# A change to a kernel

A Trainium2 kernel in Tile. Each change is traced through the code before it is run; then its result is given, and at the end why.

## The inputs

From the reference program:

~~~python
D_MODEL = 2048
BATCH = 1
SEQ = 1024
DEPTH = 1
D_MIX = D_MODEL
RET_HEAD_DIM = 128
RET_HEADS = (D_MIX // 2) // RET_HEAD_DIM
RET_WIDTH = RET_HEADS * RET_HEAD_DIM
RET_CHUNK = 128
RET_THETA = 10000.0
RET_DECAY_BASE = 5
GN_EPS = 1e-5
ATT_HEAD_DIM = 128
ATT_HEADS = (D_MIX - RET_WIDTH) // ATT_HEAD_DIM
ATT_KV_HEADS = 2
ATT_WIDTH = ATT_HEADS * ATT_HEAD_DIM
ATT_KV_WIDTH = ATT_KV_HEADS * ATT_HEAD_DIM
WINDOW = 128
ATT_BLOCK = 128
ROPE_THETA = 500000.0
ROPE_DIMS = ATT_HEAD_DIM // 4
NORM_EPS = 1e-6
MASK_VALUE = -1e30
D_IN_PROJ = 4 * RET_WIDTH + 2 * ATT_WIDTH + 2 * ATT_KV_WIDTH
kernel_name = "hybrid_retention_window_gqa_block"
_drawn_inputs = setup_inputs
def setup_inputs(seed: int = 0) -> dict:
    key = jax.random.key(seed)
    ks = jax.random.split(key, 10)
    x = jax.random.normal(ks[0], (BATCH, SEQ, D_MODEL), jnp.float32)
    w_in = jax.random.normal(ks[1], (DEPTH, D_MODEL, D_IN_PROJ), jnp.float32) * (D_MODEL ** -0.5)
    w_out = jax.random.normal(ks[2], (DEPTH, D_MIX, D_MODEL), jnp.float32) * (D_MIX ** -0.5)
    norm_w = 1.0 + 0.01 * jax.random.normal(ks[3], (DEPTH, D_MODEL), jnp.float32)
    exps = RET_DECAY_BASE + jnp.arange(RET_HEADS, dtype=jnp.float32)
    base_logit = jnp.log(2.0 ** exps - 1.0)
    decay_fwd = base_logit[None] + 0.01 * jax.random.normal(ks[4], (DEPTH, RET_HEADS), jnp.float32)
    decay_bwd = base_logit[None] + 0.01 * jax.random.normal(ks[5], (DEPTH, RET_HEADS), jnp.float32)
    gn_w = 1.0 + 0.01 * jax.random.normal(ks[6], (DEPTH, RET_WIDTH), jnp.float32)
    gn_b = 0.01 * jax.random.normal(ks[7], (DEPTH, RET_WIDTH), jnp.float32)
    sink = jax.random.normal(ks[8], (DEPTH, ATT_HEADS), jnp.float32)
    final_norm_w = 1.0 + 0.01 * jax.random.normal(ks[9], (D_MODEL,), jnp.float32)
    return {"x": x, "w_in": w_in, "w_out": w_out, "norm_w": norm_w,
            "decay_fwd": decay_fwd, "decay_bwd": decay_bwd, "gn_w": gn_w, "gn_b": gn_b,
            "sink": sink, "final_norm_w": final_norm_w}
def setup_inputs(seed=0):
    import zlib
    import numpy as np
    out = dict(_drawn_inputs(seed))
    spreads = {}
    factors = {'norm_w': 7.269, 'gn_w': 8.0, 'gn_b': 8.0, 'sink': 8.0, 'final_norm_w': 5.569}
    for name, (base, spread) in spreads.items():
        noise = np.random.default_rng([zlib.crc32(name.encode()), seed]).standard_normal(out[name].shape)
        drawn = base * np.exp(spread * noise) if base else spread * noise
        out[name] = __import__('jax').numpy.asarray(drawn.astype(out[name].dtype))
    for name, factor in factors.items():
        out[name] = (out[name] * factor).astype(out[name].dtype)
    return out
~~~

## The kernel

This version passes the check below. Parts that the changes do not touch are left out, as marked.

~~~python
from collections import deque
from contextlib import ExitStack
from functools import partial
import concourse.bass as bass
import concourse.tile as tile
from concourse import mybir
from concourse.masks import make_identity
from concourse._compat import with_exitstack
F32 = mybir.dt.float32
F32R = mybir.dt.float32r
BF16 = mybir.dt.bfloat16
AF = mybir.ActivationFunctionType
# ... lines 13 to 15 left out
DRAM = bass.MemoryType.DRAM
P = 128
S = 1024
D = 2048
KT = D // P
NT = S // P
HALF = 512
RH = 8
AH = 8
KVH = 2
GN_EPS = 1e-5
NORM_EPS = 1e-6
SCALE = float(P) ** -0.5
# ... lines 29 to 45 stand in the diff
    ctx: ExitStack,
    tc: tile.TileContext,
    x, w_in, w_out, norm_w, decay_fwd, decay_bwd, gn_w, gn_b, sink, final_norm_w,
    rot_r, rot_a, dist_f, dist_b, steps, band,
    out,
):
    nc = tc.nc
    x, w_in, w_out, out = x[0], w_in[0], w_out[0], out[0]
    const = ctx.enter_context(tc.tile_pool(name="const", bufs=1))
    dram = ctx.enter_context(tc.tile_pool(name="dram", bufs=1, space=DRAM))
    psp = ctx.enter_context(tc.tile_pool(name="psp", bufs=4, space=PSUM))
    def right(name):
        return tc.tile_pool(name=name, bufs=1, reuse_waits="tile", side="right")
    def pj():
        return psp.tile([P, HALF], F32, name="pj", tag="pj", bufs=4)
    def ax():
        return psp.tile([P, HALF], F32, name="ax", tag="ax", bufs=4)
    def low(dst, src, high):
        nc.vector.tensor_tensor(out=dst, in0=src, in1=high.bitcast(F32), op=ALU.subtract)
    def split(dst_h, dst_l, src):
        nc.scalar.copy(out=dst_h, in_=src)
        low(dst_l, src, dst_h)
    def add(dst, a, b):
        nc.vector.tensor_tensor(out=dst, in0=a, in1=b, op=ALU.add)
    def sub(dst, a, b):
        nc.vector.tensor_tensor(out=dst, in0=a, in1=b, op=ALU.subtract)
    def mm3(po, aH, aL, bH, bL, first=True, last=True, **kw):
        nc.tensor.matmul(po, aH, bH, start=first, stop=False, **kw)
        nc.tensor.matmul(po, aH, bL, start=False, stop=False, **kw)
        nc.tensor.matmul(po, aL, bH, start=False, stop=last, **kw)
    def blk(i, n=1):
        return slice(i * P, (i + n) * P)
    def half(i):
        return slice(i * HALF, (i + 1) * HALF)
    def chunks(t):
        return t.rearrange("p (c e) -> p c e", e=P)
    ctx.enter_context(tc.manual_schedule(engines={mybir.EngineType.PE}))
    jobs = []
    def start(job):
        if next(job, True) is None:
            jobs.append(job)
    def tick():
        jobs[:] = [j for j in jobs if next(j, True) is None]
    def idle(n):
        for _ in range(n):
            yield
    def together(*parts):
        parts = list(parts)
        while parts:
            parts = [p for p in parts if next(p, True) is None]
            yield
# ... lines 97 to 112 stand in the diff
    def ct():
        return wp.tile([P, HALF], F32, name="ct", tag="ct", bufs=8)
    def operand(src):
# ... lines 116 to 142 stand in the diff
        put(1, b11)
        yield
        put(2, b21)
        yield
        t1, t2 = tmp(), tmp()
        sub(t1, b12, b11)
        sub(t2, b22, t1)
        put(6, t2)
        yield
        put(5, t1)
        yield
        sub(b12, b22, b12)
        put(7, b12)
        yield
        put(3, b22)
        yield
        sub(t2, b21, t2)
        put(4, t2)
# ... lines 161 to 174 stand in the diff
            if i == 4:
                store(1, 0, t)
            else:
                held[i, a] = t
        else:
# ... lines 180 to 192 stand in the diff
                held = {}
                for i in PRODUCTS:
                    prepare()
# ... lines 196 to 201 stand in the diff
                                k == 0 and i in (1, 2, 5), k == M - 1, skip_group_check=True)
# ... lines 203 to 222 stand in the diff
        t = combp.tile([P, 2, D], F32, name="xt", tag=f"c{i}")
# ... lines 224 to 325 stand in the diff
            for t in range(4):
                nc.tensor.transpose(pt[:, blk(t)], src[:, blk(b * 4 + t)], ident)
# ... lines 328 to 333 stand in the diff
        while clock[0] < max(since[b] for b in blocks) + 8:
            yield
    def attention():
        with right("att") as att:
            bnd = att.tile([P, 3 * P], F32, name="bnd")
            nc.sync.dma_start(out=bnd, in_=band)
            snk = att.tile([P, AH], F32, name="snk")
            nc.sync.dma_start(out=snk, in_=sink.to_broadcast([P, AH]))
# ... lines 342 to 356 left out
            def heads(i):
# ... lines 358 to 361 left out
                st = {}
                def window(n):
                    return max(n - 1, 0), min(n + 2, NT)
                def queries(n):
                    st["q", n] = qH, qL = [att.tile([P, 2, P], F32R, name="qb" + c, bufs=2) for c in "HL"]
                    split(qH, qL, q[:, :, blk(n)])
                def scores(n):
# ... lines 369 to 372 left out
                    for h in range(2):
                        sp = ax()
                        mm3(sp[:, 0:w], qH[:, h], qL[:, h], kH[:, lo * P:hi * P], kL[:, lo * P:hi * P])
                        st["s", n, h] = s = att.tile([P, 3 * P + 1], F32, name="s", bufs=4)
# ... lines 377 to 386 left out
                def turn(n):
                    lo, hi = window(n)
                    st["p", n] = pH, pL = [att.tile([P, 3, 2, P], F32R, name="p" + c) for c in "HL"]
                    for h in range(2):
                        s, pt = st.pop(("s", n, h)), ax()
                        for j in range(hi - lo):
                            nc.tensor.transpose(pt[:, blk(j)], s[:, blk(j)], ident)
                        split(pH[:, 0:hi - lo, h], pL[:, 0:hi - lo, h], chunks(pt[:, 0:(hi - lo) * P]))
                def values(n):
# ... lines 396 to 399 left out
                    po = st["po"].rearrange("p (n h e) -> p n h e", n=2, h=2)
# ... lines 401 to 410 left out
                for n in range(NT + 2):
# ... lines 412 to 416 left out
                    if 1 <= n <= NT:
                        turn(n - 1)
                    yield
                    if n + 1 < NT:
                        queries(n + 1)
                    yield
            yield from needs("akv")
            yield from rotate_att(att, (T_AK, T_AK + 1))
            yield from needs("aq0")
# ... lines 426 to 434 stand in the diff
            yield from heads(6)
        yield from retention()
    def retention():
        with right("ret") as ret:
            H2 = 2 * RH
            small = {n: ret.tile([P, H2], F32, name=n) for n in ("dec", "lg", "au", "az", "aq", "qd", "kd", "cd")}
# ... lines 441 to 457 left out
            for n in (17, 15, 13, 11, 9, 7, 5, 3, 1):
                nc.vector.tensor_tensor(out=lg, in0=lg, in1=aq, op=ALU.mult)
                nc.vector.tensor_scalar(out=lg, in0=lg, scalar1=1.0 / n, scalar2=None, op0=ALU.add)
            nc.vector.tensor_tensor(out=lg, in0=lg, in1=az, op=ALU.mult)
            nc.vector.tensor_scalar(out=dec, in0=dec, scalar1=0.0, scalar2=None, op0=ALU.min)
            nc.vector.scalar_tensor_tensor(out=lg, in0=lg, scalar=-2.0, in1=dec, op0=ALU.mult, op1=ALU.add)
            nc.scalar.activation(out=qd[:, 0:RH], in_=lg[:, 0:RH], func=AF.Exp, scale=stp[:, 0:1])
            nc.scalar.activation(out=qd[:, RH:H2], in_=lg[:, RH:H2], func=AF.Exp, scale=stp[:, 1:2])
            nc.scalar.activation(out=kd[:, 0:RH], in_=lg[:, 0:RH], func=AF.Exp, scale=stp[:, 2:3])
# ... lines 467 to 478 stand in the diff
                nc.vector.tensor_scalar(out=dT, in0=dT, scalar1=SCALE, scalar2=None, op0=ALU.mult)
                yield from idle(4)
                v = ret.tile([P, NT, P], F32, name="v_tok")
# ... lines 482 to 487 stand in the diff
                    yield
# ... lines 489 to 495 stand in the diff
                    kvp = ax()
                    todo = []
                    for i in range(i0, min(i0 + 2, NT - 1)):
                        for d in range(2):
                            c, to = (NT - 1 - i, NT - 2 - i) if d else (i, i + 1)
# ... lines 501 to 506 stand in the diff
                        if i == 0:
                            nc.vector.tensor_copy(out=cur[:, d], in_=p)
                        else:
                            nc.vector.scalar_tensor_tensor(out=cur[:, d], in0=prev[:, d], scalar=cd[:, d * RH + h:d * RH + h + 1],
                                                           in1=p, op0=ALU.mult, op1=ALU.add)
# ... lines 512 to 533 stand in the diff
                        yy = y[:, c0 + a0:c0 + a1]
                        nc.vector.scalar_tensor_tensor(
# ... lines 536 to 685 stand in the diff
            c = half(g)
            nc.vector.tensor_tensor(out=r[:, c], in0=po, in1=r[:, c], op=ALU.add)
            junk = op.tile([P, HALF], BF16, name="junk", bufs=1)
            nc.scalar.activation(out=junk, in_=r[:, c], func=AF.Square, accum_out=ssq[:, t, g:g + 1])
            if g == LG - 1:
                part[t] = op.tile([P, 1], F32, name="part", bufs=8)
                nc.vector.tensor_reduce(out=part[t], in_=ssq[:, t, 0:LG], axis=AX.X, op=ALU.add)
# ... lines 693 to 695 left out
        def finish(r, t):
            rows = blk(t)
            rs = op.tile([P, 1], F32, name="rs", bufs=2)
            nc.vector.tensor_scalar(out=rs, in0=ssq[:, t, LG:GROUPS], scalar1=part[t], scalar2=1.0 / D, op0=ALU.add, op1=ALU.mult)
            nc.gpsimd.tensor_tensor(out=rs, in0=rs, in1=neg_half[:, 0:1], op=ALU.pow)
            q = [half(g) for g in range(GROUPS)]
            nc.vector.tensor_scalar(out=r[:, q[0]], in0=r[:, q[0]], scalar1=rs, scalar2=None, op0=ALU.mult)
            nc.vector.scalar_tensor_tensor(out=r[:, q[3]], in0=r[:, q[3]], scalar=rs, in1=fw[:, q[3]], op0=ALU.mult, op1=ALU.mult)
            for c in q[1:3]:
                nc.scalar.mul(r[:, c], r[:, c], rs)
            for c in q if t == NT - 1 else (slice(0, D),):
# ... lines 707 to 713 stand in the diff
            def early(g, kk):
                if late and kk % 3 == 1:
# ... lines 716 to 725 stand in the diff
                else:
                    load_r(0)
                for t in range(4):
                    residual(po[t], rt[t], 4 * hf + t, g)
                    if g == LG:
                        late.append(partial(finish, rt[t], 4 * hf + t))
        load_r(LG)
# ... lines 733 to 739 stand in the diff
    import numpy as np
    f32 = np.float32
    def angles(half, theta):
        inv = (np.float64(theta) ** (-np.arange(half) / half)).astype(f32)
        a = (inv[:, None] * np.arange(S, dtype=f32)[None, :]).astype(np.float64)
        return np.cos(a).astype(f32), np.sin(a).astype(f32)
    def rotation(half, theta):
# ... lines 747 to 762 left out
def kernel(**inputs):
# ... lines 764 to 772 left out
    for name, v in given.items():
        a = _np.ascontiguousarray(v)
        arrays[f"in_{name}_dram"] = a
        args.append(nc.dram_tensor(f"in_{name}_dram", a.shape, _mybir.dt.from_np(a.dtype), kind="ExternalInput").ap())
    for i, (shape, dtype) in enumerate(_OUTS):
        dt = _mybir.dt.from_np(_np.dtype(dtype))
        args.append(nc.dram_tensor(f"out_{i}_dram", shape, dt, kind="ExternalOutput").ap())
# ... lines 780 to 783 left out
~~~

## The check

Each version is built for the chip and then run in the instruction-level simulator with its race detector on. The run must end, and the outputs must be finite and agree with the reference within bounds. A version can fail by a data race, a semaphore race, a deadlock, NaN or inf, wrong values, a read of memory that it has not written, or a refusal by the build. The simulator fills memory that was never written with NaN and refuses most reads of bytes that still belong to an earlier tile. Tile gives a tile its slot at its first write; tiles of one tag take their slots in the order in which the code first writes them, while other ready work may be reordered; a deadlock over slots is found when the kernel is built.

## Change 1, to the kernel above

~~~diff
--- before.py
+++ after.py
@@ -29,17 +29,14 @@
 M = 4
 PRODUCTS = (1, 2, 6, 5, 7, 3, 4)
 ON_X = (1, 6, 7, 4)
-LAST_PART = KT // 2
 BLOCKS = {
     "akv": 5120, "aq0": 4096, "aq1": 4608, "ag0": 5632, "ag1": 6144,
     "rk0": 1024, "rk1": 1536, "rq0": 0, "rq1": 512, "rv0": 2048, "rv1": 2560, "rg0": 3072, "rg1": 3584,
 }
 T_RQ, T_RK, T_RV, T_RG, T_AQ, T_AK, T_AV, T_AG = 0, 8, 16, 24, 32, 40, 42, 44
-PHASES = (
-    (0, ("akv", "aq0", "aq1", "rk0", "rq0", "rv0")),
-    (1, ("akv", "aq0", "aq1", "rk0", "rq0", "rv0", "rk1", "rq1", "rv1", "ag0", "ag1", "rg0", "rg1")),
-    (0, ("rk1", "rq1", "rv1", "ag0", "ag1", "rg0", "rg1")),
-)
+QKV = ("akv", "aq0", "aq1", "rk0", "rq0", "rv0", "rk1", "rq1", "rv1")
+GATES = ("ag0", "ag1", "rg0", "rg1")
+PHASES = ((0, QKV), (1, QKV + GATES), (0, GATES))
 AHEAD = 2
 @with_exitstack
 def hybrid_layer_kernel(
@@ -97,16 +94,15 @@
     pr = [dram.tile([P, S], F32, name=f"pr{i}") for i in range(52)]
     mix = [dram.tile([P, S], F32, name=f"mix{i}") for i in range(KT)]
     kept = [{i: dram.tile([P, 2, M, HALF], F32R, name=f"kept{k}_{i}") for i in PRODUCTS} for k in range(2)]
-    h_scr = [dram.tile([P, M, S], F32, name=f"h_scr{s}") for s in range(2)]
     ident = const.tile([P, P], F32, name="ident")
     make_identity(nc, ident)
-    vec_t = const.tile([P, 2 * RH], F32, name="vec_t")
-    gw, gb = vec_t[:, 0:RH], vec_t[:, RH:]
+    vec_t = const.tile([P, KT + 2 * RH], F32, name="vec_t")
+    nw, gw, gb = vec_t[:, 0:KT], vec_t[:, KT:KT + RH], vec_t[:, KT + RH:]
+    rms = const.tile([P, NT], F32, name="rms")
     neg_half = const.tile([P, NT], F32, name="neg_half")
     nc.vector.memset(neg_half, -0.5)
-    strassen = ExitStack()
-    combp = strassen.enter_context(tc.tile_pool(name="comb", bufs=1))
-    wp = strassen.enter_context(tc.tile_pool(name="wp", bufs=1))
+    combp = ctx.enter_context(tc.tile_pool(name="comb", bufs=1))
+    wp = ctx.enter_context(tc.tile_pool(name="wp", bufs=1))
     w_v = w_in.rearrange("(k p) c -> p k c", p=P)
     def comb_tile(i):
         return combp.tile([P, 2, M, HALF], F32R, name=f"c{i}", tag=f"c{i}")
@@ -116,27 +112,41 @@
         wH, wL = (wp.tile([P, M, 2 * P], F32R, name=n, tag=n, bufs=AHEAD) for n in ("wH", "wL"))
         split(wH, wL, src)
         return wH, wL
+    def quarter(part, b, n, k):
+        t = wp.tile([P, M, 2 * P], F32, name=f"a{n}{k}", tag=f"a{n}{k}")
+        k0, c0 = (2 * part + k - 1) * M, BLOCKS[b] + 2 * P * (n - 1)
+        nc.sync.dma_start(out=t, in_=w_v[:, k0:k0 + M, c0:c0 + 2 * P])
+        return t
+    QUARTERS = ((1, 1), (1, 2), (2, 1), (2, 2))
+    units = [(part, b) for part, blocks in PHASES for b in blocks]
+    w_next = {}
     def operands():
-        for part, blocks in PHASES:
-            for b in blocks:
-                r = []
-                for s in range(2):
-                    r.append(wp.tile([P, M, HALF], F32, name=f"r{s}", tag=f"r{s}"))
-                    k0 = (2 * part + s) * M
-                    nc.sync.dma_start(out=r[s], in_=w_v[:, k0:k0 + M, BLOCKS[b]:BLOCKS[b] + HALF])
-                (a11, a21), (a12, a22) = ((t[:, :, 0:2 * P], t[:, :, 2 * P:]) for t in r)
-                yield operand(a11)
-                yield operand(a12)
-                s2 = wp.tile([P, M, 2 * P], F32, name="s2", tag="s2")
-                sub(a11, a11, a21)
-                sub(s2, a22, a11)
-                yield operand(s2)
-                add(a21, a21, a22)
-                yield operand(a21)
-                yield operand(a11)
-                sub(a12, a12, s2)
-                yield operand(a12)
-                yield operand(a22)
+        for u in range(len(units)):
+            a = dict(w_next)
+            def then(n, k):
+                if u + 1 < len(units):
+                    w_next[n, k] = quarter(*units[u + 1], n, k)
+            a11, a12, a21, a22 = (a[q] for q in QUARTERS)
+            yield operand(a11)
+            yield operand(a12)
+            s2 = wp.tile([P, M, 2 * P], F32, name="s2", tag="s2")
+            sub(a11, a11, a21)
+            sub(s2, a22, a11)
+            yield operand(s2)
+            add(a21, a21, a22)
+            op = operand(a21)
+            then(2, 1)
+            yield op
+            op = operand(a11)
+            then(1, 1)
+            yield op
+            sub(a12, a12, s2)
+            op = operand(a12)
+            then(1, 2)
+            yield op
+            op = operand(a22)
+            then(2, 2)
+            yield op
     def combine(b11, b12, b21, b22, tmp, sink):
         def put(i, src):
             split(*sink(i), src)
@@ -161,14 +171,17 @@
         yield
     done, seen = set(), set()
     comb = {}
-    def evict(b, i, a, bank, held):
-        first = b not in seen
-        def store(n, m, t):
-            dst = pr[BLOCKS[b] // P + 2 * n + a][:, half(m)]
+    stores = []
+    def flush():
+        for first, dst, t in stores:
             if first:
                 nc.sync.dma_start(out=dst, in_=t)
             else:
                 nc.gpsimd.dma_start(out=dst, in_=t, accum_op=ALU.add)
+        stores.clear()
+    def evict(b, i, a, bank, held):
+        def store(n, m, t):
+            stores.append((b not in seen, pr[BLOCKS[b] // P + 2 * n + a][:, half(m)], t))
         if i in (1, 6, 5, 4):
             t = ct()
             nc.scalar.copy(out=t, in_=bank)
@@ -180,13 +193,11 @@
             t = held.pop(({2: 1, 7: 5, 3: 6}[i], a))
             add(t, bank, t)
             store(*{2: (0, 0), 7: (1, 1), 3: (0, 1)}[i], t)
-    def project(on_done):
-        ops, ready = operands(), deque()
-        def prepare():
-            if (op := next(ops, None)) is not None:
-                ready.append(op)
-        for _ in range(AHEAD - 1):
-            prepare()
+    ops, ready = operands(), deque()
+    def prepare():
+        if (op := next(ops, None)) is not None:
+            ready.append(op)
+    def project(on_done, on_free):
         for p, (part, blocks) in enumerate(PHASES):
             for b in blocks:
                 X, Y = [pj(), pj()], [pj(), pj()]
@@ -196,6 +207,8 @@
                     wH, wL = ready.popleft()
                     bank, c = (X if i in ON_X else Y), comb[i]
                     for k in range(M):
+                        if k == M - 1:
+                            flush()
                         for a in range(2):
                             w = blk(a)
                             mm3(bank[a], wH[:, k, w], wL[:, k, w], c[:, 0, k], c[:, 1, k],
@@ -203,20 +216,18 @@
                             if k == M - 1:
                                 evict(b, i, a, bank[a], held)
                         advance()
-                    if b == blocks[-1] and p + 1 < len(PHASES):
-                        comb[i] = comb_tile(i)
-                        for hl in range(2):
-                            nc.gpsimd.dma_start(out=comb[i][:, hl], in_=kept[PHASES[p + 1][0]][i][:, hl])
+                    if b == blocks[-1]:
+                        on_free(p, i)
                 if b in seen:
                     done.add(b)
                 seen.add(b)
                 on_done(p, b)
+        flush()
+    PART = D // 2
     stp_ = ExitStack()
     st = stp_.enter_context(right("st"))
-    for i in PRODUCTS:
-        if i in (1, 2, 6):
-            comb[i] = comb_tile(i)
-    nwb = st.tile([P, D], F32, name="nwb", tag="nwb")
+    for i in (1, 2, 6):
+        comb[i] = comb_tile(i)
     src0 = st.tile([P, 2, M, S], F32, name="src0")
     xt = []
     for i in (5, 7, 3, 4):
@@ -224,102 +235,105 @@
         xt += [t[:, 0], t[:, 1]]
     def load_x(t):
         for c in range(2):
-            c = slice(c * S, (c + 1) * S)
+            c = slice(c * PART, (c + 1) * PART)
             nc.sync.dma_start(out=xt[t][:, c], in_=x[blk(t), c])
     def norm_x(t):
         ss = st.tile([P, 2], F32, name="ss", bufs=4)
         for i in range(2):
-            c = slice(i * S, (i + 1) * S)
+            c = slice(i * PART, (i + 1) * PART)
             junk = wp.tile([P, S], BF16, name="junk", tag="ct", bufs=8)
             if i:
                 nc.vector.tensor_tensor_reduce(out=junk, in0=xt[t][:, c], in1=xt[t][:, c], scale=1.0, scalar=0.0,
                                                op0=ALU.mult, op1=ALU.add, accum_out=ss[:, i:i + 1])
             else:
                 nc.scalar.activation(out=junk, in_=xt[t][:, c], func=AF.Square, accum_out=ss[:, i:i + 1])
-        rs = st.tile([P, 1], F32, name="rs", bufs=4)
+        rs = rms[:, t:t + 1]
         add(rs, ss[:, 0:1], ss[:, 1:2])
         nc.vector.tensor_scalar(out=rs, in0=rs, scalar1=1.0 / D, scalar2=NORM_EPS, op0=ALU.mult, op1=ALU.add)
         nc.gpsimd.tensor_tensor(out=rs, in0=rs, in1=neg_half[:, 0:1], op=ALU.pow)
-        for i in range(2):
-            c = slice(i * S, (i + 1) * S)
-            nc.vector.scalar_tensor_tensor(out=xt[t][:, c], in0=xt[t][:, c], scalar=rs, in1=nwb[:, c],
-                                           op0=ALU.mult, op1=ALU.mult)
-    def turn_x(t, q):
+        nc.vector.tensor_scalar(out=xt[t][:, 0:PART], in0=xt[t][:, 0:PART], scalar1=rs, scalar2=None, op0=ALU.mult)
+    def turn(dst, parts, k):
         pt = ax()
-        for i in range(4):
-            nc.tensor.transpose(pt[:, blk(i)], xt[t][:, blk(4 * q + i)], ident)
-        if q < 2:
-            nc.scalar.copy(out=src0[:, q, :, blk(t)], in_=chunks(pt))
-        else:
-            sg = st.tile([P, M, P], F32, name="sg", bufs=3)
-            nc.scalar.copy(out=sg, in_=chunks(pt))
-            nc.sync.dma_start(out=h_scr[q - 2][:, :, blk(t)], in_=sg)
-    parts = []
-    def rest_of_x():
-        for t in (6, 7):
-            for q in range(4):
-                turn_x(t, q)
-                yield
-        for i in (5, 7, 3, 4):
-            comb[i] = comb_tile(i)
-        for _ in range(5):
-            for p in parts:
-                next(p)
-        stp_.close()
-        start(second_part())
-        for i in PRODUCTS:
-            for hl in range(2):
-                yield from idle(3)
-                nc.sync.dma_start(out=kept[0][i][:, hl].bitcast(F32), in_=comb[i][:, hl].bitcast(F32))
+        for i, part in enumerate(parts):
+            nc.tensor.transpose(pt[:, blk(i)], part, ident)
+        nc.scalar.activation(out=dst, in_=pt, func=AF.Copy, scale=nw[:, k:k + 1])
+    def turn_x(m, k):
+        turn(src0[:, k // M, k % M, half(m)], [xt[4 * m + i][:, blk(k)] for i in range(4)], k)
     def second_part():
+        x2 = x[:, PART:].rearrange("s (h c) -> s h c", h=2)
         with right("k2") as k2:
             for j in range(2):
                 src = k2.tile([P, 2, 2, S], F32, name="src")
-                for s in range(2):
-                    nc.sync.dma_start(out=src[:, s], in_=h_scr[s][:, 2 * j:2 * j + 2])
+                for m in range(2):
+                    xp = []
+                    for t in range(4 * m, 4 * m + 4):
+                        xp.append(k2.tile([P, 2, 2 * P], F32, name="xp", bufs=4))
+                        nc.sync.dma_start(out=xp[-1], in_=x2[blk(t), :, 2 * P * j:2 * P * (j + 1)])
+                        yield
+                    yield from idle(3)
+                    for i in range(4):
+                        nc.vector.tensor_scalar(out=xp[i], in0=xp[i], scalar1=rms[:, 4 * m + i:4 * m + i + 1], scalar2=None, op0=ALU.mult)
+                    yield from idle(3)
+                    for s in range(2):
+                        for i in range(2):
+                            turn(src[:, s, i, half(m)], [xp[t][:, s, blk(i)] for t in range(4)], (2 + s) * M + 2 * j + i)
+                            yield
                 out_of = {}
                 def sink(i):
                     out_of[i] = [k2.tile([P, 2, HALF], F32R, name="sk" + c, bufs=2) for c in "HL"]
                     return out_of[i]
-                yield from idle(6)
+                yield from idle(2)
                 for _ in combine(*(src[:, s, :, half(m)] for s in range(2) for m in range(2)),
                                  lambda: k2.tile([P, 2, HALF], F32, name="tt", bufs=2), sink):
+                    yield from idle(3)
                     for i in list(out_of):
                         for n, t in enumerate(out_of.pop(i)):
                             nc.sync.dma_start(out=kept[1][i][:, n, 2 * j:2 * j + 2].bitcast(F32), in_=t.bitcast(F32))
-                    yield from idle(4)
-    nc.sync.dma_start(out=nwb, in_=norm_w.to_broadcast([P, D]))
+        for i in PRODUCTS:
+            for hl in range(2):
+                yield from idle(5)
+                nc.sync.dma_start(out=kept[0][i][:, hl].bitcast(F32), in_=comb[i][:, hl].bitcast(F32))
+    vec = st.tile([KT + 2 * RH, P], F32, name="vec")
+    for r0, n, src in ((0, KT, norm_w), (KT, RH, gn_w), (KT + RH, RH, gn_b)):
+        nc.sync.dma_start(out=vec[r0:r0 + n, :], in_=src[0].rearrange("(k p) -> k p", p=P))
     for t in range(4):
         load_x(t)
-    vec = st.tile([2 * RH, P], F32, name="vec")
-    for r0, src in ((0, gn_w), (RH, gn_b)):
-        nc.sync.dma_start(out=vec[r0:r0 + RH, :], in_=src[0].rearrange("(k p) -> k p", p=P))
+        if t in (1, 2):
+            w_next[1, t] = quarter(*units[0], 1, t)
+    for t in range(4, NT):
+        load_x(t)
+        if t in (5, 6):
+            w_next[2, t - 4] = quarter(*units[0], 2, t - 4)
     pv = ax()
-    nc.tensor.transpose(pv[:, 0:2 * RH], vec, ident[0:2 * RH, 0:2 * RH])
-    nc.scalar.copy(out=vec_t, in_=pv[:, 0:2 * RH])
-    def rotate(pool, table, rows, partners):
+    nc.tensor.transpose(pv[:, 0:KT + 2 * RH], vec, ident[0:KT + 2 * RH, 0:KT + 2 * RH])
+    nc.scalar.copy(out=vec_t, in_=pv[:, 0:KT + 2 * RH])
+    def rotate(pool, table, sets):
         for m in range(2):
-            xr, xs, cs = (pool.tile([P, HALF], F32, name=n, tag=n) for n in ("rx", "rs", "rt"))
-            for t, of in ((xr, rows), (xs, partners)):
-                n = of[0][2]
-                for i, (c, r, _) in enumerate(of):
-                    nc.sync.dma_start(out=t[i * n:(i + 1) * n], in_=pr[c][r:r + n, half(m)])
-            np_ = rows[0][2] * len(rows)
-            for k, t in ((0, xr), (1, xs)):
-                if k:
-                    cs = pool.tile([P, HALF], F32, name="rt", tag="rt")
-                nc.sync.dma_start(out=cs, in_=table[:, k, half(m)])
-                nc.vector.tensor_tensor(out=t[0:np_], in0=t[0:np_], in1=cs[0:np_], op=ALU.mult)
+            cs = [pool.tile([P, HALF], F32, name=f"rt{k}") for k in range(2)]
+            for k in range(2):
+                nc.sync.dma_start(out=cs[k], in_=table[:, k, half(m)])
+            for of in sets:
+                ts = [pool.tile([P, HALF], F32, name=f"rx{k}") for k in range(2)]
+                for t, runs in zip(ts, of):
+                    n = runs[0][2]
+                    for i, (c, r, _) in enumerate(runs):
+                        nc.sync.dma_start(out=t[i * n:(i + 1) * n], in_=pr[c][r:r + n, half(m)])
+                    yield
+                yield from idle(5)
+                n = of[0][0][2]
+                u = slice(0, n * len(of[0]))
+                for t, f in zip(ts, cs):
+                    nc.vector.tensor_tensor(out=t[u], in0=t[u], in1=f[u], op=ALU.mult)
+                    yield
+                add(ts[0][u], ts[0][u], ts[1][u])
+                yield from idle(2)
+                for i, (c, r, _) in enumerate(of[0]):
+                    nc.sync.dma_start(out=pr[c][r:r + n, half(m)], in_=ts[0][i * n:(i + 1) * n])
                 yield
-            add(xr[0:np_], xr[0:np_], xs[0:np_])
-            n = rows[0][2]
-            for i, (c, r, _) in enumerate(rows):
-                nc.sync.dma_start(out=pr[c][r:r + n, half(m)], in_=xr[i * n:(i + 1) * n])
-            yield
-    def rotate_att(pool, tiles):
-        return rotate(pool, rot_a, [(c, 0, 32) for c in tiles], [(c, r, 16) for c in tiles for r in (16, 0)])
-    def rotate_ret(pool, c):
-        return rotate(pool, rot_r, [(c, 0, P)], [(c, 64, 64), (c, 0, 64)])
+    def rotate_att(pool, *sets):
+        return rotate(pool, rot_a, [([(c, 0, 32) for c in tiles], [(c, r, 16) for c in tiles for r in (16, 0)]) for tiles in sets])
+    def rotate_ret(pool, h):
+        return rotate(pool, rot_r, [([(c, 0, P)], [(c, 64, 64), (c, 0, 64)]) for c in (T_RK + h, T_RQ + h)])
     def transposed(src):
         for b in range(2):
             pt = ax()
@@ -328,6 +342,7 @@
             yield b, pt
     clock = [0]
     since = {}
+    finished = set()
     def needs(*blocks):
         while not all(b in done for b in blocks):
             yield
@@ -426,9 +441,8 @@
             yield from rotate_att(att, range(T_AQ, T_AQ + 4))
             yield from idle(4)
             yield from load_kv(0)
-            yield from heads(0)
             yield from needs("aq1")
-            yield from rotate_att(att, range(T_AQ + 4, T_AQ + 8))
+            yield from together(heads(0), rotate_att(att, range(T_AQ + 4, T_AQ + 8)))
             yield from heads(2)
             yield from load_kv(1)
             yield from heads(4)
@@ -467,12 +481,16 @@
             nc.scalar.activation(out=kd[:, RH:H2], in_=lg[:, RH:H2], func=AF.Exp, scale=stp[:, 3:4])
             nc.scalar.activation(out=cd, in_=lg, func=AF.Exp, scale=stp[:, 4:5])
             nc.vector.tensor_scalar(out=kd, in0=kd, scalar1=SCALE, scalar2=None, op0=ALU.mult)
+            loaded, busy = {}, set()
+            def load(h):
+                loaded[h] = []
+                for c, name, tag in ((T_RV, "vT", "vdq"), (T_RK, "kT", "kT"), (T_RQ, "qT", "qT")):
+                    t = ret.tile([P, S], F32, name=name, tag=tag)
+                    nc.sync.dma_start(out=t, in_=pr[c + h])
+                    loaded[h].append(t)
             def head(h):
-                kT, qT = (ret.tile([P, S], F32, name=n) for n in ("kT", "qT"))
-                vT = ret.tile([P, S], F32, name="vT", tag="vdq")
-                for t, c in ((vT, T_RV), (kT, T_RK), (qT, T_RQ)):
-                    nc.sync.dma_start(out=t, in_=pr[c + h])
-                dT = ret.tile([P, P], F32, name="dT", bufs=2)
+                vT, kT, qT = loaded.pop(h)
+                dT = ret.tile([P, P], F32, name="dT")
                 nc.vector.tensor_scalar(out=dT, in0=df, scalar1=lg[:, h:h + 1], scalar2=None, op0=ALU.mult)
                 nc.vector.scalar_tensor_tensor(out=dT, in0=db, scalar=lg[:, RH + h:RH + h + 1], in1=dT, op0=ALU.mult, op1=ALU.add)
                 nc.scalar.activation(out=dT, in_=dT, func=AF.Exp)
@@ -482,6 +500,19 @@
                 for b, pt in transposed(vT):
                     nc.scalar.copy(out=v[:, 4 * b:4 * b + 4], in_=chunks(pt))
                     yield
+                sds = []
+                for b in range(2):
+                    sc = ax()
+                    for t in range(4):
+                        c = blk(4 * b + t)
+                        nc.tensor.matmul(sc[:, blk(t)], kT[:, c], qT[:, c], start=True, stop=True)
+                    sd = ret.tile([P, 4, P], F32, name="sd", tag="sd", bufs=2)
+                    nc.vector.tensor_tensor(out=sd, in0=chunks(sc),
+                                            in1=dT.rearrange("p (o e) -> p o e", o=1).broadcast_to([P, 4, P]), op=ALU.mult)
+                    sds.append(sd)
+                    yield
+                while busy:
+                    yield
                 k_tok = ret.tile([P, NT, P], F32, name="k_tok", tag="y")
                 for b, pt in transposed(kT):
                     nc.scalar.copy(out=k_tok[:, 4 * b:4 * b + 4], in_=chunks(pt))
@@ -489,7 +520,7 @@
                 vd = ret.tile([P, NT, 2, P], F32, name="vd", tag="vdq")
                 for d in range(2):
                     nc.scalar.mul(vd[:, :, d], v, kd[:, d * RH + h:d * RH + h + 1])
-                yield
+                yield from idle(3)
                 sH, sL = (ret.tile([P, NT, 2, P], F32R, name="s" + c) for c in "HL")
                 prev = None
                 for i0 in range(0, NT - 1, 2):
@@ -501,6 +532,7 @@
                             p = kvp[:, blk(len(todo))]
                             nc.tensor.matmul(p, k_tok[:, c], vd[:, c, d], start=True, stop=True)
                             todo.append((i, d, to, p))
+                    yield
                     for i, d, to, p in todo:
                         if d == 0:
                             cur = ret.tile([P, 2, P], F32, name="st", bufs=2)
@@ -512,22 +544,20 @@
                         split(sH[:, to, d], sL[:, to, d], cur[:, d])
                         if d == 1:
                             prev = cur
-                    yield
-                    yield
+                            yield
                 qhl = ret.tile([P, 2, S], F32R, name="qhl", tag="vdq")
                 qH, qL = qhl[:, 0], qhl[:, 1]
                 split(qH, qL, qT)
                 y = ret.tile([P, NT, P], F32, name="y", tag="y")
                 bn = ret.tile([P, NT, 6], F32, name="bn")
                 mv = ret.tile([P, NT, 2], F32, name="mv")
+                yield from idle(3)
                 def cross(c0):
                     cr = ax().rearrange("p (c d e) -> p c d e", d=2, e=P)
                     for t in range(2):
                         c = c0 + t
                         lo, hi = (1 if c == 0 else 0), (1 if c == NT - 1 else 2)
                         mm3(cr[:, t, lo:hi], qH[:, blk(c)], qL[:, blk(c)], sH[:, c, lo:hi], sL[:, c, lo:hi])
-                    return cr
-                def add_cross(c0, cr):
                     for d in range(2):
                         a0 = 1 if (c0 == 0 and d == 0) else 0
                         a1 = 1 if (c0 == NT - 2 and d == 1) else 2
@@ -536,150 +566,193 @@
                             out=yy, in0=cr[:, a0:a1, d], scalar=qd[:, d * RH + h:d * RH + h + 1], in1=yy,
                             op0=ALU.mult, op1=ALU.add)
                 for b in range(2):
-                    sc = ax()
-                    for t in range(4):
-                        c = blk(4 * b + t)
-                        nc.tensor.matmul(sc[:, blk(t)], kT[:, c], qT[:, c], start=True, stop=True)
-                    sd = ret.tile([P, 4, P], F32, name="sd", tag="sd", bufs=2)
-                    nc.vector.tensor_tensor(out=sd, in0=chunks(sc),
-                                            in1=dT.rearrange("p (o e) -> p o e", o=1).broadcast_to([P, 4, P]), op=ALU.mult)
-                    yield from idle(2)
-                    cr0 = cross(4 * b)
-                    yield
                     yi = ax()
                     for t in range(4):
-                        nc.tensor.matmul(yi[:, blk(t)], sd[:, t], v[:, 4 * b + t], start=True, stop=True)
+                        nc.tensor.matmul(yi[:, blk(t)], sds[b][:, t], v[:, 4 * b + t], start=True, stop=True)
                     nc.scalar.copy(out=y[:, 4 * b:4 * b + 4], in_=chunks(yi))
-                    add_cross(4 * b, cr0)
-                    yield
-                    add_cross(4 * b + 2, cross(4 * b + 2))
-                    for c in range(4 * b, 4 * b + 4):
-                        nc.vector.bn_stats(out=bn[:, c], in_=y[:, c])
-                        nc.vector.bn_aggr(out=mv[:, c], in_=bn[:, c])
-                    yield
+                    yield
+                    for c0 in (4 * b, 4 * b + 2):
+                        cross(c0)
+                        yield
+                if h + 1 < RH:
+                    yield from needs(*(n + str((h + 1) // 4) for n in ("rk", "rq", "rv")))
+                    while h + 1 not in rotated:
+                        yield
+                    load(h + 1)
+                busy.add(h)
+                start(normed(h, y, bn, mv))
+            def normed(h, y, bn, mv):
+                for c in range(NT):
+                    nc.vector.bn_stats(out=bn[:, c], in_=y[:, c])
+                    nc.vector.bn_aggr(out=mv[:, c], in_=bn[:, c])
+                    if c % 4 == 3:
+                        yield
                 rs = ret.tile([P, NT], F32, name="rstd")
                 nc.vector.tensor_scalar(out=rs, in0=mv[:, :, 1], scalar1=GN_EPS, scalar2=None, op0=ALU.add)
                 nc.gpsimd.tensor_tensor(out=rs, in0=rs, in1=neg_half, op=ALU.pow)
+                yield from idle(2)
                 for c in range(NT):
                     nc.vector.tensor_scalar(out=y[:, c], in0=y[:, c], scalar1=mv[:, c, 0:1], scalar2=rs[:, c:c + 1],
                                             op0=ALU.subtract, op1=ALU.mult)
-                yield from idle(4)
+                    if c % 4 == 3:
+                        yield
+                yield from idle(3)
+                outs = []
                 for b, pt in transposed(y.rearrange("p c e -> p (c e)")):
-                    yo = ret.tile([P, HALF], F32, name="yo", tag="sd", bufs=2)
+                    yo = ct()
                     nc.scalar.activation(out=yo, in_=pt, func=AF.Identity, scale=gw[:, h:h + 1], bias=gb[:, h:h + 1])
-                    nc.sync.dma_start(out=mix[h][:, half(b)], in_=yo)
-                    yield
-            yield from needs("rk0", "rq0")
-            yield from rotate_ret(ret, T_RK)
-            yield from rotate_ret(ret, T_RQ)
-            for h in range(RH):
-                yield from needs(*(n + str(h // 4) for n in ("rk", "rq", "rv")))
-                more = []
-                if h + 1 < RH:
-                    n = h + 1
-                    def rotations(n=n):
-                        yield from needs("rk" + str(n // 4), "rq" + str(n // 4))
-                        yield from rotate_ret(ret, T_RK + n)
-                        yield from rotate_ret(ret, T_RQ + n)
-                    more = [rotations()]
-                yield from together(head(h), *more)
+                    outs.append((mix[h][:, half(b)], yo))
+                    yield
+                busy.discard(h)
+                yield
+                for dst, yo in outs:
+                    nc.sync.dma_start(out=dst, in_=yo)
+                finished.add(h)
+            rotated = set()
+            def rotations():
+                for h in range(RH):
+                    yield from needs("rk" + str(h // 4), "rq" + str(h // 4))
+                    yield from rotate_ret(ret, h)
+                    yield from idle(3)
+                    rotated.add(h)
+            turning = rotations()
+            def heads():
+                while 0 not in rotated:
+                    yield
+                yield from needs("rv0")
+                load(0)
+                for h in range(RH):
+                    yield from head(h)
+                while len(finished) < RH:
+                    yield
+            yield from together(heads(), turning)
     def advance():
         clock[0] += 1
         tick()
+    parts = [combine(*(src0[:, s, 2 * j:2 * j + 2, half(m)] for s in range(2) for m in range(2)),
+                     lambda: st.tile([P, 2, HALF], F32, name="tt", bufs=4),
+                     lambda i, j=j: tuple(comb[i][:, hl, 2 * j:2 * j + 2] for hl in range(2))) for j in range(2)]
+    started = []
+    def rest_of_x():
+        yield
+        for t in (6, 7):
+            norm_x(t)
+            yield
+        yield
+        for j in range(2):
+            for s in range(2):
+                for k in range(2):
+                    turn_x(1, s * M + 2 * j + k)
+                if s:
+                    next(parts[j])
+                yield
+        for n in range(4):
+            i = (5, 7, 3, 4)[n]
+            comb[i] = comb_tile(i)
+            for p in parts:
+                next(p)
+                yield
+            if n < 3:
+                yield from idle(2)
+        for p in parts:
+            next(p, None)
+        stp_.close()
+        yield
+        yield from second_part()
+        started.append(True)
     for t in range(4):
         norm_x(t)
-        for q in range(4):
-            turn_x(t, q)
-    late = []
-    def in_nwb():
-        if not late:
-            t = st.tile([P, 2, 2, HALF], F32, name="late", tag="nwb")
-            late.extend((t[:, 0], t[:, 1]))
-        return late.pop()
-    tmps = (lambda: st.tile([P, 2, HALF], F32, name="tt", bufs=2), in_nwb)
-    parts += [combine(*(src0[:, s, 2 * j:2 * j + 2, half(m)] for s in range(2) for m in range(2)),
-                      tmps[j], lambda i, j=j: tuple(comb[i][:, hl, 2 * j:2 * j + 2] for hl in range(2))) for j in range(2)]
-    for _ in range(2):
-        for p in parts:
-            next(p)
-    for t in range(4, 8):
-        load_x(t)
-        norm_x(t)
-        if t < 6:
-            for q in range(4):
-                turn_x(t, q)
+    prepare()
+    for s in range(2):
+        for j in range(2):
+            for k in range(2):
+                turn_x(0, s * M + 2 * j + k)
+            next(parts[j])
+        norm_x(4 + s)
     start(rest_of_x())
+    def on_free(p, i):
+        if p + 1 < len(PHASES):
+            assert started
+            comb[i] = comb_tile(i)
+            for hl in range(2):
+                nc.gpsimd.dma_start(out=comb[i][:, hl], in_=kept[PHASES[p + 1][0]][i][:, hl])
+        else:
+            free_for_y(i)
     def on_done(p, b):
         if b in done:
             since.setdefault(b, clock[0])
         if p == 1 and b == "akv":
             start(attention())
-    project(on_done)
-    strassen.close()
     GROUPS = D // HALF
+    LG = GROUPS - 1
     order = list(range(RH, KT)) + list(range(RH))
-    hpool = ctx.enter_context(tc.tile_pool(name="hpool", bufs=1, reuse_waits="tile"))
-    wop = ctx.enter_context(tc.tile_pool(name="wop", bufs=1, reuse_waits="tile"))
-    fw = wop.tile([P, D], F32, name="fw")
     yt = [{}, {}]
-    def load_part(src, dst):
-        raw = wop.tile([P, HALF], F32, name="w_raw", tag="w_raw", bufs=3)
-        nc.sync.dma_start(out=raw, in_=src)
+    y_free = [[], []]
+    def free_for_y(i):
+        hf = 0 if i in (1, 2, 6, 5) else 1
+        y4 = combp.tile([P, 2, M, HALF], F32R, name="y", tag=f"c{i}")
+        y_free[hf] += [y4[:, :, q] for q in range(M)]
+        if i == 7:
+            start(load_ys(0, RH))
+    def load_ys(hf, n):
+        for _ in range(n):
+            load_y(hf, len(yt[hf]))
+            yield
+    def load_y(hf, kk):
+        t = order[kk]
+        raw = wp.tile([P, 2, HALF], F32, name="yr", tag=("a21", "s2")[kk % 2])
+        o, g = raw[:, 0], raw[:, 1]
+        nc.sync.dma_start(out=o, in_=mix[t][:, half(hf)])
+        nc.sync.dma_start(out=g, in_=pr[T_RG + t if t < RH else T_AG + t - RH][:, half(hf)])
+        nc.scalar.activation(out=g, in_=g, func=AF.Silu)
+        nc.vector.tensor_tensor(out=o, in0=o, in1=g, op=ALU.mult)
+        d = y_free[hf].pop(0)
+        yt[hf][kk] = d[:, 0], d[:, 1]
+        split(d[:, 0], d[:, 1], o)
+    wo_v = w_out.rearrange("(k p) c -> p k c", p=P)
+    def rows(kk, g, dst=None):
+        raw = wp.tile([P, 2, HALF], F32, name="wo", tag=f"a1{1 + len(traced) % 2}")
+        traced.append(raw)
+        nc.sync.dma_start(out=raw, in_=wo_v[:, order[kk]:order[kk] + 2, half(g)])
+        if dst is None:
+            dst = [wp.tile([P, 2, HALF], F32R, name=n, tag=n, bufs=AHEAD) for n in ("wH", "wL")]
         split(*dst, raw)
         return dst
-    def load_rows(src):
-        return load_part(src, [wop.tile([P, HALF], F32R, name=n, tag=n, bufs=4) for n in ("wH", "wL")])
-    def wide(po, left, load, also=lambda kk: None):
-        ws = {}
-        for kk in range(KT):
-            ws[kk] = load(kk)
-            todo = {0: [(0, 0), (0, 1)], 1: [(1, 0), (1, 1), (0, 2), (0, 3), (1, 2), (1, 3)]}.get(kk, [(kk, t) for t in range(4)])
-            for k, t in todo:
-                mm3(po[t], *left(k, t), *ws[k], k == 0, k == KT - 1)
-            advance()
-            also(kk)
-    y4 = {}
-    def slot(dtype, shape, c, kk):
-        if kk % 4 == 0:
-            y4[c] = hpool.tile([P, 4] + shape, dtype, name="slot", tag=f"h{c}{kk // 4}")
-        return y4[c][:, kk % 4]
-    def load_y(hf, kk):
-        t = order[kk]
-        while t < RH and jobs:
-            advance()
-        if hf:
-            raw = [wop.tile([P, HALF], F32, name="y_raw", tag="y_raw", bufs=4) for _ in range(2)]
-        else:
-            raw = slot(F32, [2, HALF], "L", kk)
-            raw = [raw[:, 0], raw[:, 1]]
-        nc.sync.dma_start(out=raw[0], in_=mix[t][:, half(hf)])
-        nc.sync.dma_start(out=raw[1], in_=pr[T_RG + t if t < RH else T_AG + t - RH][:, half(hf)])
-        nc.scalar.activation(out=raw[1], in_=raw[1], func=AF.Silu)
-        nc.vector.tensor_tensor(out=raw[0], in0=raw[0], in1=raw[1], op=ALU.mult)
-        t = slot(F32R, [2, HALF], "HL"[hf], kk)
-        yt[hf][kk] = t[:, 0], t[:, 1]
-        split(t[:, 0], t[:, 1], raw[0])
-    def load_wo(kk, g, resident=False):
-        src = w_out[blk(order[kk]), half(g)]
-        if not resident:
-            return load_rows(src)
-        t = slot(F32R, [2, HALF], "H", kk)
-        return load_part(src, (t[:, 0], t[:, 1]))
-    def left(hf):
-        return lambda kk, t: [a[:, blk(t)] for a in yt[hf][kk]]
+    traced = []
+    groups = [(hf, g) for hf in range(2) for g in range(GROUPS - hf)]
+    def wide_operands():
+        yield from ops_in
+        for hf, g in groups:
+            for kk in range(0, KT, 2):
+                yield rows(kk, g)
+    ops_in = ops
+    ops = wide_operands()
+    project(on_done, on_free)
     def group(hf, g, also=lambda kk: None):
-        def load(kk):
-            if hf == 0 and g == 0:
-                load_y(0, kk)
-            return load_wo(kk, g)
         po = [(pj if g % 2 == 0 else ax)() for t in range(4)]
-        wide(po, left(hf), load, also)
+        for kk in range(0, KT, 2):
+            while hf == g == 0 and kk + 1 not in yt[0]:
+                if len(yt[0]) >= RH and jobs and (len(yt[0]) - RH) not in finished:
+                    advance()
+                else:
+                    load_y(0, len(yt[0]))
+            prepare()
+            wH, wL = ready.popleft()
+            for k, t in ((k, t) for ts in ((0, 1), (2, 3)) for k in range(2) for t in ts):
+                yH, yL = yt[hf][kk + k]
+                mm3(po[t], yH[:, blk(t)], yL[:, blk(t)], wH[:, k], wL[:, k], kk + k == 0, kk + k == KT - 1)
+            for k in range(2):
+                advance()
+                also(kk + k)
         return po
     po = group(0, 0)
     assert not jobs
-    nc.sync.dma_start(out=fw, in_=final_norm_w.rearrange("(o d) -> o d", o=1).to_broadcast([P, D]))
     with right("op") as op:
-        LG = GROUPS - 1
+        fw = op.tile([P, D], F32, name="fw")
+        nc.sync.dma_start(out=fw, in_=final_norm_w.rearrange("(o d) -> o d", o=1).to_broadcast([P, D]))
+        spare = [wp.tile([P, 2, HALF], F32R, name="y", tag=n) for n in ("a22",)]
+        spare += [op.tile([P, 2, HALF], F32R, name="y", tag=f"y{i}") for i in range(3)]
+        y_free[1] += spare
         part = {}
         ssq = op.tile([P, NT, GROUPS], F32, name="ssq")
         def residual(po, r, t, g):
@@ -707,7 +780,7 @@
                 nc.sync.dma_start(out=out[rows, c], in_=r[:, c])
         ws, late = {}, []
         for hf in range(2):
-            rt = [op.tile([P, D], F32, name="r", bufs=6) for t in range(4)]
+            rt = [op.tile([P, D], F32, name="r", bufs=4) for t in range(4)]
             def load_r(g):
                 for t in range(4):
                     nc.sync.dma_start(out=rt[t][:, half(g)], in_=x[blk(4 * hf + t), half(g)])
@@ -716,10 +789,16 @@
                     late.pop(0)()
                 if hf == 0 and kk % 3 == 0 and len(yt[1]) < KT:
                     load_y(1, len(yt[1]))
-                if hf == 1 and g and kk % 2 == 1:
-                    ws[len(ws)] = load_wo(len(ws), LG, True)
-                if kk == KT // 2:
+                if hf == 1 and g and kk % 4 == 3:
+                    k = len(ws)
+                    if k % M == 0:
+                        last.append(combp.tile([P, 2, M, HALF], F32R, name="wo", tag=f"c{(1, 2, 6, 5)[k // M]}"))
+                    for n in range(2):
+                        ws[k + n] = last[-1][:, 0, k % M + n], last[-1][:, 1, k % M + n]
+                    rows(k, LG, [last[-1][:, hl, k % M:k % M + 2] for hl in range(2)])
+                if kk == (KT // 2 if hf == 0 or g else KT - 4):
                     load_r(g)
+            last = []
             for g in range(GROUPS - hf):
                 if hf or g:
                     po = group(hf, g, lambda kk: early(g, kk))
@@ -733,7 +812,7 @@
         for t in range(4):
             po = ax()
             for kk in range(KT):
-                mm3(po, *left(1)(kk, t), *ws[kk], kk == 0, kk == KT - 1)
+                mm3(po, *(a[:, blk(t)] for a in yt[1][kk]), *ws[kk], kk == 0, kk == KT - 1)
             residual(po, rt[t], 4 + t, LG)
             finish(rt[t], 4 + t)
 def _tables():
~~~

### Trace

1. Hunks in order.
- `PHASES`: 9, 13 and 4 blocks.
- `vec_t` gains `nw`; `rms` is new; `comb` and `wp` stay open to the end.
- `quarter` and `operands`: tags `a11` to `a22`, prefetched by `then`.
- `flush` and `evict`: stores to `pr` are deferred; `ct` tiles live longer.
- `project`: shared `ops`, `on_free`.
- `norm_x`, `turn`, `second_part`: scale by `nw`, x reread into `xp`, `kept[0]` stored last.
- `rotate`: tags `rt0`, `rt1`, `rx0`, `rx1`.
- attention: `heads(0)` beside a rotation.
- retention: `load`, `sds`, `normed`, `busy`, `rotated`, `finished`.
- `rest_of_x` and the prologue.
- output stage: y in tags `c*`, `a22`, `y0..2`; `rows`; `r` with `bufs=4`.

2. Quarters. Old `(a11, a21)` were the column halves of row block s=0. `quarter` takes rows from `k` and columns from `n`, so `QUARTERS` gives the same four. Each `then` follows the last read: `add(a21, a21, a22)` and `operand(a21)` precede `then(2, 1)`, and `operand(a22)` precedes `then(2, 2)`. All four first quarters are loaded before the first `prepare()`. `ops_in` resumes the same generator, so no operand is skipped.

3. Norm weight. Row k of `vec` is `norm_w[128k:128k+128]`; after the 32-row transpose `nw[p, k]` matches feature 128k+p, the partition of `pt`. In `second_part` the feature is 1024+512s+256j+128i, that is block 8+4s+2j+i, equal to `(2 + s) * M + 2 * j + i`. ScalarE reads PSUM and writes SBUF with a [128,1] scale. The Trainium skill, "ScalarE activation tables: per-element evaluation and per-set limits", allows a per-partition scale pointer and notes that Copy gets its own operand handling, without naming a refusal. This stays a small open point.

4. Is a `comb` tile read before it is written? The prologue does `put(1, b11)` after s=0 and `put(2, b21)` after s=1, both m=0. Ticks of `rest_of_x`: 1 and 2 norm t=6, 7; 3 idle; 4 to 7 turn m=1, with `put(6)` at 5 and 7. Product 6 starts after tick 8. `put(5)` falls at 8 and 9 (needed after 12), `put(7)` at 12, 13 (16), `put(3)` at 16, 17 (20), `put(4)` at 20, 21 (24). The `xt` tiles in `c5`, `c7`, `c3`, `c4` have all had their last read by tick 7. `tt` needs two tiles per part, four in all, and has `bufs=4`.

5. `assert started`. `second_part` begins at tick 23. Each j costs 2×14+2+7×3 = 51 ticks, and the `kept[0]` stores 14×5 = 70, ending near tick 195. The first `on_free` comes at 8×28+4 = 228. The assertion holds, and both `kept` sets are written before any reload.

6. Deferred stores. `done.add(b)` precedes the flush of product 4's stores, which happens at `k == M - 1` of the next block, three ticks later. Does a reader of `pr` slip in? `needs` holds until `max(since[b] ...) + 8`, five ticks past the flush. `rg1` is flushed by the closing `flush()` before `group(0, 0)` loads any `T_RG` tile. `b not in seen` is evaluated at `store`, before `seen.add(b)`.

7. `ct` slots. Product 2's pair is flushed before product 6 allocates. The peak is two tiles each of 6 and 5 plus two `yo`: six of eight.

8. Retention tags. `vdq` runs `vT`, `vd`, `qhl`, then the next `vT` in `load(h + 1)`, after the last `cross`. `k_tok` shares `y` with the previous head; `while busy` holds it until `busy.discard(h)`, which follows the transposes of `y`. Both `sd` tiles fit `bufs=2` and are read by `yi` before the next head writes. `cross` now follows the copy of `yi` into `y`. `kvp` is held over yields only after `normed` has evacuated its `pt`, so `ax` is not exhausted. `load` waits for `rotated`. `start(normed(...))` appends to `jobs` during the comprehension, which visits the new item and keeps it.

9. Last block. `free_for_y(7)` starts `load_ys(0, 8)` with 16 entries in `y_free[0]`. Tag `a21` was last read for product 5; `sub(a12, a12, s2)` is traced in product 7's `prepare()`, so `s2` is free too. `mix[8..15]` come from attention, started about 440 ticks earlier; its loop bodies are partly left out, but the printed loop is ten trips per pair of heads. `ag0` and `ag1` precede `rg1`.

10. `assert not jobs`. At kk=14 the loop advances until `finished` holds 7, in tick T, when `normed` ends. At T+1 `heads()` ends and `together` yields once more; at T+2 retention returns. The two `advance()` calls of kk=14 supply exactly these, and `ret` is closed before `op` opens.

11. Output stage. Seven groups of eight pairs match the 56 `rows` yielded; `order[kk]:order[kk] + 2` is contiguous for even kk. `y_free[1]` has 12+1+3 = 16 entries, with 18 chances to load at `kk % 3 == 0`. `ws` fills at kk=3, 7, 11, 15 of g=1, 2: 16 entries, in tags whose hf=0 y tiles are spent. With `bufs=4`, the hf=1 `r` is first written at kk=12 (`KT - 4`), after the four `finish` calls at kk=1, 4, 7, 10. No slot waits on later code.

12. Space per partition. Fixed: `comb` 114688, `wp` 53248 (`ct` 16384, `wH`/`wL` 16384, quarters 16384, `s2` 4096), `const` 704: 168640. The passing version held about 56064 in `st` on the same base, about 224600 bytes, above the 208 KiB that the Trainium skill, "SBUF — State Buffer", gives with the descriptor scratch reserved. The working limit therefore lies between 224600 and the physical 229376.
- New `st`: about 49800. `k2`: 49152. `op`: 8192+12288+32768+1024 plus small tiles, about 54700, total 223300. All are below the old peak.
- `ret`: 512+8192+8192+512+4096+4096+16384+2048+4096+288+8192 = 56608, total 225248, plus `df`, `db`, `stp` from lines left out. Growth is 2048−512+64 = 1600 bytes.
- `att` grows by 2048; its sum cannot be formed.
The printed totals stay under 229376, with a thin margin.

13. Weighing. No fault follows from the printed lines. The possible ones, in order: refusal for space in `ret` or `att`, then the Copy with a pointer scale, then the zero-margin `assert not jobs`. The riskiest new access is the read of `pr` after deferred stores, closed by `while clock[0] < max(since[b] for b in blocks) + 8` and the final `flush()`. The version is expected to pass.

Verdict before the run: it passes the check (chance of passing: 70 in 100).

### Result

The version passed the check. It also gave the right result on a Trainium2 chip.

## Why change 1 passed

A near version deadlocked:

~~~text
DeadlockException: Deadlock detected!
Tile kT_10257 (needed by I-10258, InstDMACopy from kernel.py::489) is waiting for a slot of tag 'kT' (without tag= or offset=, a tile's tag is its name) of pool 'ret' (bufs=1); all of that tag's slots are held by kT_9666.
Tile qT_10259 (needed by I-10260, InstDMACopy from kernel.py::489) is waiting for a slot of tag 'qT' (without tag= or offset=, a tile's tag is its name) of pool 'ret' (bufs=1); all of that tag's slots are held by qT_9668.
Tile yr_9778 (needed by I-9779, InstDMACopy from kernel.py::704) is waiting for a slot of tag 's2' of pool 'wp' (bufs=1); all of that tag's slots are held by yr_9735.
[cut]
~~~

From that version to this one:

~~~diff
--- before.py
+++ after.py
@@ -691,5 +691,6 @@
     def free_for_y(i):
         hf = 0 if i in (1, 2, 6, 5) else 1
-        y_free[hf] += [combp.tile([P, 2, M, HALF], F32R, name="y", tag=f"c{i}")[:, :, q] for q in range(M)]
+        y4 = combp.tile([P, 2, M, HALF], F32R, name="y", tag=f"c{i}")
+        y_free[hf] += [y4[:, :, q] for q in range(M)]
         if i == 7:
             start(load_ys(0, RH))
~~~

The tightest place was the reuse of the `comb` tags for the y operands. `combp` has `bufs=1`, so each tag `c{i}` has one slot. `free_for_y` must make one tile per tag and hand out its four slices: `y4 = combp.tile(...)`, then `[y4[:, :, q] for q in range(M)]`.

The near version called `combp.tile` inside the comprehension, making four tiles per tag. The deciding rule is Tile's, as the check states it: a tile gets its slot at its first write. The second y tile of `c1` needs the slot of the first, which is read until the last hf=0 group (g=3). Yet group (0, 0) needs the second tile at kk+k=1, and PE runs in traced order under `manual_schedule`. That closes the cycle.

The cut message shows only the consequences. `yr_9778` waits for `s2` held by `yr_9735`, likely the kk=1 load, whose `split` cannot write its y tile. `kT_10257` and `qT_10259` likely wait because later retention work on PE, which the release of the earlier `kT` and `qT` needs, is traced after the stalled `mm3` of group (0, 0). Tile found this at build, so that version never reached a chip.

The trace in hindsight. Steps 9 and 11 come nearest to it: 16 y entries per half, in spent tags but for `y0` to `y2`. The trace did not ask why one tile per tag matters. Step 7, "six of eight", holds. Product 5's tiles are stored by product 7 and flushed only at `k == M - 1` of product 3, so 6 (2), 5 (2) and two `yo` coexist: six with `yo`, as stated. One figure in step 12 is false: the growth leaves out the 32 bytes of `rms`, so it is 2048−512+64+32 = 1632 bytes, not 1600; the totals already include them.

Steps 6, 9 and 12 rested on left-out lines, and the limit in step 12 was inferred. The build and the chip run settle the space in `ret` and `att`, the Copy with a pointer scale, and `assert not jobs`.

To carry over. When a `bufs=1` tag is reused for several values that are live together, check that `tile()` is called once and sliced. A call inside the comprehension makes one tile per slice, and they compete for the single slot.
